# A change to a kernel

A Trainium2 kernel in Tile. Each change is traced through the code before it is run; then its result is given, and at the end why.

## The inputs

From the reference program:

~~~python
D_MODEL = 2048
BATCH = 1
SEQ = 256
DEPTH = 2
HEAD_DIM = 128
MIX_WIDTH = D_MODEL
GDN_HEADS = MIX_WIDTH // (2 * HEAD_DIM)
GDN_WIDTH = GDN_HEADS * HEAD_DIM
LRU_WIDTH = MIX_WIDTH - GDN_WIDTH
LRU_BLOCK = HEAD_DIM
LRU_BLOCKS = LRU_WIDTH // LRU_BLOCK
FOX_HEADS = MIX_WIDTH // (2 * HEAD_DIM)
FOX_WIDTH = FOX_HEADS * HEAD_DIM
MOBA_HEADS = (MIX_WIDTH - FOX_WIDTH) // HEAD_DIM
MOBA_WIDTH = MOBA_HEADS * HEAD_DIM
CONV_WIDTH = 4
GDN_CHUNK = 64
LRU_C = 8.0
FOX_Q_BLOCK = 128
MOBA_BLOCK = 256
MOBA_TOPK = 3
MOBA_Q_CHUNK = 16
ROPE_THETA = 500000.0
ROPE_DIM = HEAD_DIM // 4
D_FF = ((8 * D_MODEL + 3 * 256 - 1) // (3 * 256)) * 256
NORM_EPS = 1e-6
N_EVEN = (DEPTH + 1) // 2
N_ODD = DEPTH // 2
AB_SIZES = (GDN_WIDTH, GDN_WIDTH, GDN_WIDTH, GDN_WIDTH, GDN_HEADS, GDN_HEADS, LRU_WIDTH, LRU_WIDTH)
AB_IN = 4 * GDN_WIDTH + 2 * GDN_HEADS + 2 * LRU_WIDTH
CD_SIZES = (FOX_WIDTH, FOX_WIDTH, FOX_WIDTH, FOX_HEADS, MOBA_WIDTH, MOBA_WIDTH, MOBA_WIDTH)
~~~

The reference program's inputs, by name, type and shape:

~~~text
x: float32 [1, 256, 2048]
ab_norm: float32 [1, 2048]
ab_w_in: float32 [1, 2048, 6160]
ab_conv_qkv: float32 [1, 4, 3072]
ab_a_log: float32 [1, 8]
ab_dt_bias: float32 [1, 8]
ab_out_norm: float32 [1, 128]
ab_lru_conv_w: float32 [1, 4, 1024]
ab_lru_conv_b: float32 [1, 1024]
ab_lru_wa: float32 [1, 8, 128, 128]
ab_lru_ba: float32 [1, 1024]
ab_lru_wx: float32 [1, 8, 128, 128]
ab_lru_bx: float32 [1, 1024]
ab_lru_lambda: float32 [1, 1024]
ab_w_out: float32 [1, 2048, 2048]
cd_norm: float32 [1, 2048]
cd_w_in: float32 [1, 2048, 6152]
cd_f_bias: float32 [1, 8]
cd_w_out: float32 [1, 2048, 2048]
ffn_norm: float32 [2, 2048]
ffn_w_gate: float32 [2, 2048, 5632]
ffn_w_up: float32 [2, 2048, 5632]
ffn_w_down: float32 [2, 5632, 2048]
final_norm: float32 [2048]
~~~

## The kernel

This version passes the check below. Parts that the changes do not touch are left out, as marked.

~~~python
import concourse.bass as bass
from concourse import mybir
from concourse.mybir import dt
F32, F32R, I32 = dt.float32, dt.float32r, dt.int32
AF = mybir.ActivationFunctionType
ALU = mybir.AluOpType
AX = mybir.AxisListType
PSUM = bass.MemoryType.PSUM
D = 2048
T = 256
NK = D // 128
NH = 8
FF = 5632
NJ = FF // 128
NB = FF // 512
EPS = 1e-6
SCALE = 128 ** -0.5
_COLS = [("n0", 16), ("n1", 16), ("n2", 16), ("n3", 16), ("cq", 96), ("cl", 32), ("clb", 8),
         ("lba", 8), ("lbx", 8), ("lam", 8), ("on", 1), ("alog", 8), ("dtb", 8), ("fb", 8)]
COL, _o = {}, 0
for _n, _w in _COLS:
    COL[_n] = (_o, _o + _w)
    _o += _w
NCOL = _o
_TABS = [("ident", 128), ("e16", 16), ("e8", 8), ("ones", 128), ("vm", 128), ("u", 128), ("mz", 128), ("mneg", 128), ("mb", 128),
         ("ml", 32), ("i16", 16), ("half", 2)]
TAB, _o = {}, 0
for _n, _w in _TABS:
    TAB[_n] = (_o, _o + _w)
    _o += _w
NTAB = _o
NTAB0 = 152
HB = 8
class Phase:
    def tile(self, *a, **k):
        return self.pool.tile(*a, **k)
def body(tc, A, out):
    nc = tc.nc
    PE, S, V, G = nc.tensor, nc.scalar, nc.vector, nc.gpsimd
    from contextlib import ExitStack
    es = ExitStack()
    pool = lambda name, bufs, **kw: es.enter_context(tc.tile_pool(name=name, bufs=bufs, **kw))
    cst = pool("cst", 1)
    res = pool("res", 1)
    wr = pool("wr", 3)
    wh = pool("wh", 4)
    wl = pool("wl", 3)
    acc = pool("acc", 4, space=PSUM)
    msp = pool("msp", 4, space=PSUM)
    mx, ogp = Phase(), Phase()
    loads, more = [0], []
    def phase(mixer):
        st = ExitStack()
        sub = lambda name, bufs: st.enter_context(tc.tile_pool(name=name, bufs=bufs))
        ogp.pool = sub("og" if mixer else "hid", 3 if mixer else 1)
        mx.pool = sub("mx" if mixer else "fx", 1)
        more[:] = [] if mixer else [1]
        return st
    def ms(shape, name):
        return msp.tile(shape, F32, tag="ms", name=name)
    h = res.tile([128, 2, D], F32, name="h")
    X = res.tile([128, NK, 2, T], F32R, name="X", tag="X")
    tab = cst.tile([128, NTAB], F32, name="tab")
    col = cst.tile([128, NCOL], F32, name="col")
    nc.sync.dma_start(col[:, 0:16], A["col"][:, 0:16])
    with tc.tile_pool(name="warm", bufs=1) as wp:
        wz = wp.tile([128, 256], F32, name="wz")
        V.memset(wz, 0.0)
        S.activation(wz[:, 0:1], wz[:, 1:2], AF.Copy)
        Pz = ms([128, 256], "Pz")
        for _ in range(11):
            PE.matmul(Pz, wz[:, 128:256], wz[:, 0:256], start=True, stop=True)
    tb = {n: tab[:, a:b] for n, (a, b) in TAB.items()}
    cl = {n: col[:, a:b] for n, (a, b) in COL.items()}
    def rsqrt(y, x, tmp):
        V.tensor_scalar(out=tmp.bitcast(I32), in0=x.bitcast(I32), scalar1=1, scalar2=None, op0=ALU.logical_shift_right)
        V.tensor_scalar(out=y.bitcast(I32), in0=tmp.bitcast(I32), scalar1=-1, scalar2=0x5F3759DF,
                        op0=ALU.mult, op1=ALU.add)
        for _ in range(3):
            V.tensor_tensor(out=tmp, in0=y, in1=y, op=ALU.mult)
            V.scalar_tensor_tensor(out=tmp, in0=tmp, scalar=-0.5, in1=x, op0=ALU.mult, op1=ALU.mult)
            V.scalar_tensor_tensor(out=y, in0=tmp, scalar=1.5, in1=y, op0=ALU.add, op1=ALU.mult)
    def log1p_exp_negabs(y, x, n, name):
        u = mx.tile([128, n], F32, name=name + "_u", tag="sm", bufs=12)
        z = mx.tile([128, n], F32, name=name + "_z", tag="sm", bufs=12)
        z2 = mx.tile([128, n], F32, name=name + "_z2", tag="sm", bufs=12)
        V.scalar_tensor_tensor(out=u, in0=x, scalar=-1.0, in1=x, op0=ALU.mult, op1=ALU.min)
        S.activation(u, u, AF.Exp)
        yield
        V.tensor_scalar_add(z, u, 2.0)
        V.reciprocal(z, z)
        V.tensor_tensor(out=z, in0=z, in1=u, op=ALU.mult)
        V.tensor_tensor(out=z2, in0=z, in1=z, op=ALU.mult)
        V.tensor_scalar(out=y, in0=z2, scalar1=2.0 / 19, scalar2=2.0 / 17, op0=ALU.mult, op1=ALU.add)
        for c in (15, 13, 11, 9, 7, 5, 3, 1):
            V.tensor_tensor(out=y, in0=y, in1=z2, op=ALU.mult)
            V.tensor_scalar_add(y, y, 2.0 / c)
        V.tensor_tensor(out=y, in0=y, in1=z, op=ALU.mult)
    tasks, done = [], set()
    count = [0]
    def start(gen, pace=2):
        if next(gen, tasks) is not tasks:
            tasks.append([count[0], gen, pace])
    def step(t):
        tasks.remove(t)
        if next(t[1], tasks) is not tasks:
            tasks.append([count[0], *t[1:]])
    def run(gen):
        while True:
            try:
                next(gen)
            except StopIteration as e:
                return e.value
    def need(what):
        while what not in done:
            step(tasks[0])
    def finish():
        while tasks:
            step(tasks[0])
    def tick():
        count[0] += 1
        n = 0
        for t in list(tasks):
            if count[0] - t[0] >= t[2] and n < 2:
                step(t)
                n += 1
    def load(src):
        loads[0] += 1
        if more and loads[0] % 4 == 0:
            raw = mx.tile([128, 1024], F32, name="raw4", tag="raw4", bufs=1)
        else:
            raw = wr.tile([128, 1024], F32, name="raw")
        nc.sync.dma_start(raw, src)
        return raw
    def split(raw):
        hi = wh.tile([128, 1024], F32R, name="whi")
        lo = wl.tile([128, 1024], F32R, name="wlo")
        S.copy(hi, raw)
        V.tensor_sub(lo, raw, hi.bitcast(F32))
        return hi, lo
    def unit(src):
        return split(load(src))
    def wstat(src, wide=False, mid=None):
        n = 2 if wide else 1
        P = acc.tile([128, n, T], F32, name="Pw", tag="acc")
        for u in range(2):
            hi, lo = (t.rearrange("p (k n) -> p k n", n=128) for t in unit(src[u]))
            for kk in range(8):
                k = 8 * u + kk
                if wide:
                    PE.matmul(P.rearrange("p a b -> p (a b)"), hi[:, kk], X[:, k].rearrange("p a b -> p (a b)"),
                              start=k == 0, stop=False)
                else:
                    PE.matmul(P[:, 0], hi[:, kk], X[:, k, 0], start=k == 0, stop=False)
                    PE.matmul(P[:, 0], hi[:, kk], X[:, k, 1], start=False, stop=False)
                PE.matmul(P[:, 0], lo[:, kk], X[:, k, 0], start=False, stop=k == NK - 1)
            if u == 1 and mid:
                mid()
            tick()
        return P if wide else P[:, 0]
    def first(srcs, w):
        xt = ogp.tile([128, NK, T], F32, name="xt", tag="og")
        Ps = [ms([128, T], "Pw") for _ in srcs]
        for q in range(4):
            ks, c = slice(4 * q, 4 * q + 4), slice(q % 2 * 512, q % 2 * 512 + 512)
            nc.sync.dma_start(xt[:, ks], A["xt"][:, ks])
            if q % 2 == 0:
                ws = [(wr.tile([128, 1024], F32, name="raw"), wh.tile([128, 1024], F32R, name="whi"),
                       wl.tile([128, 1024], F32R, name="wlo")) for _ in srcs]
            for i, (raw, _, _) in enumerate(ws):
                nc.sync.dma_start(raw[:, c], srcs[i][q // 2][:, c])
            if q == 0:
                nc.sync.dma_start(tab[:, 0:NTAB0], A["tab"][:, 0:NTAB0])
                nc.sync.dma_start(col[:, 16:], A["col"][:, 16:])
            for k in range(4 * q, 4 * q + 4):
                S.activation(X[:, k, 0], xt[:, k], AF.Copy, scale=w[:, k:k + 1])
                V.scalar_tensor_tensor(out=X[:, k, 1], in0=xt[:, k], scalar=w[:, k:k + 1], in1=X[:, k, 0].bitcast(F32),
                                       op0=ALU.mult, op1=ALU.subtract)
            for P, (raw, hi, lo) in zip(Ps, ws):
                S.copy(hi[:, c], raw[:, c])
                V.tensor_sub(lo[:, c], raw[:, c], hi[:, c].bitcast(F32))
                hi, lo = (t.rearrange("p (k n) -> p k n", n=128) for t in (hi, lo))
                for k in range(4 * q, 4 * q + 4):
                    PE.matmul(P, hi[:, k % 8], X[:, k, 0], start=k == 0, stop=False)
                    PE.matmul(P, hi[:, k % 8], X[:, k, 1], start=False, stop=False)
                    PE.matmul(P, lo[:, k % 8], X[:, k, 0], start=False, stop=k == NK - 1)
        return Ps
    def scaled(P, name, scale=1.0, tag="t1", bufs=5):
        a = mx.tile([128, T], F32, name=name, tag=tag, bufs=bufs)
        S.copy(a, P[:, 1])
        V.tensor_tensor(out=a, in0=P[:, 0], in1=a, op=ALU.add)
        if scale == 1.0:
            V.tensor_tensor(out=a, in0=a, in1=nrm["rb"], op=ALU.mult)
        else:
            V.scalar_tensor_tensor(out=a, in0=a, scalar=scale, in1=nrm["rb"], op0=ALU.mult, op1=ALU.mult)
        return a
    def xstat(xk, srcs, tail=0):
        Ps = [acc.tile([128, 512], F32, name=f"Px{t}", tag="acc") for t in range(2)]
        n = len(srcs) * 2
        held = []
        for u, src in enumerate(srcs):
            w = [t.rearrange("p (k n) -> p k n", n=512) for t in unit(src)]
            held.append((u, w))
            if u < len(srcs) - tail:
                todo, held = [(u, w, (0, 1))], []
            elif u < len(srcs) - 1:
                continue
            else:
                todo = [(*x, (t,)) for t in range(2) for x in held]
            for u1, (hi, lo), tt in todo:
                for kk in range(2):
                    k = 2 * u1 + kk
                    x = xk(k)
                    for t in tt:
                        ts = slice(t * 128, (t + 1) * 128)
                        PE.matmul(Ps[t], x[:, 0, ts], hi[:, kk], start=k == 0, stop=False)
                        PE.matmul(Ps[t], x[:, 0, ts], lo[:, kk], start=False, stop=False)
                        PE.matmul(Ps[t], x[:, 1, ts], hi[:, kk], start=False, stop=k == n - 1)
            tick()
        return Ps
    ssp = res.tile([128, 2, 4], F32, name="ssp")
    nrm = {}
    def sumsq(g, *ts):
        for t in ts or range(2):
            j = mx.tile([128, 512], F32, name="junk", tag="t2", bufs=4)
            S.activation(j, h[:, t, g * 512:(g + 1) * 512], AF.Square, accum_out=ssp[:, t, g:g + 1])
    def to_x(g, w, late=False):
        if late:
            yield
        for kt in range(4 * g, 4 * g + 4):
            P = ms([128, T], "Pt")
            for t in range(2):
                PE.transpose(P[:, t * 128:(t + 1) * 128], h[:, t, kt * 128:(kt + 1) * 128], tb["ident"])
            S.activation(X[:, kt, 0], P, AF.Copy, scale=w[:, kt:kt + 1])
            V.scalar_tensor_tensor(out=X[:, kt, 1], in0=P, scalar=w[:, kt:kt + 1], in1=X[:, kt, 0].bitcast(F32),
                                   op0=ALU.mult, op1=ALU.subtract)
    def rstd():
        x = mx.tile([128, 2], F32, name="rx", tag="sm", bufs=12)
        tmp = mx.tile([128, 2], F32, name="rt", tag="sm", bufs=12)
        rs = res.tile([128, 2], F32, name="rs", tag="rs", bufs=2)
        V.tensor_reduce(out=x, in_=ssp, axis=AX.X, op=ALU.add)
        V.tensor_scalar(out=x, in0=x, scalar1=1.0 / D, scalar2=EPS, op0=ALU.mult, op1=ALU.add)
        rsqrt(rs, x, tmp)
        nrm["rs"] = rs
    def rstd_rows():
        rs = nrm["rs"]
        dg = mx.tile([128, 2, 128], F32, name="dg", tag="t1", bufs=5)
        P = ms([128, 2, 128], "Prb")
        for t in range(2):
            V.tensor_scalar_mul(dg[:, t], tb["ident"], rs[:, t:t + 1])
            PE.matmul(P[:, t], tb["ones"], dg[:, t], start=True, stop=True)
        rb = res.tile([128, T], F32, name="rb", tag="rb", bufs=1)
        S.copy(rb, P.rearrange("p a b -> p (a b)"))
        nrm["rb"] = rb
    def out_proj(xk, srcs4, then=None, tail=0):
        for g in range(4):
            Ps = xstat(xk, srcs4(g), tail if g == 3 else 0)
            for t in range(2):
                hs = h[:, t, g * 512:(g + 1) * 512]
                V.tensor_tensor(out=hs, in0=Ps[t], in1=hs, op=ALU.add)
            if then:
                then(g)
    def norm_then(w):
        def f(g):
            sumsq(g)
            start(to_x(g, w, late=True))
            if g == 3:
                finish()
        return f
    def total(a, b, name):
        t = mx.tile([128, 1024], F32, name=name, tag="T", bufs=3)
        V.tensor_tensor(out=t, in0=a, in1=b, op=ALU.add)
        hi = mx.tile([128, 1024], F32R, name="thi", tag="thi", bufs=2)
        lo = mx.tile([128, 1024], F32R, name="tlo", tag="tlo", bufs=2)
        S.copy(hi, t)
        V.tensor_sub(lo, t, hi.bitcast(F32))
        return t, (hi, lo)
    def combine(x4):
        f = mx.tile([128, 4, T], F32, name="cf", tag="cf", bufs=1)
        c = mx.tile([128, 4, 2, 128], F32, name="cc4", tag="cc4", bufs=1)
        r = mx.tile([128, 2, 4, 2, 128], F32R, name="comb", tag="comb", bufs=2)
        V.tensor_tensor(out=f, in0=x4[:, :, 0].bitcast(F32), in1=x4[:, :, 1].bitcast(F32), op=ALU.add)
        a11, a21, a12, a22 = (f[:, 2 * j:2 * j + 2, t * 128:(t + 1) * 128] for j in range(2) for t in range(2))
        for i, (x, y) in enumerate(((a21, a22), (a21, a11), (a22, c[:, 1]), (a12, c[:, 2]))):
            V.tensor_tensor(out=c[:, i], in0=x, in1=y, op=ALU.subtract)
        S.copy(r[:, 0], c)
        V.tensor_tensor(out=r[:, 1], in0=c, in1=r[:, 0].bitcast(F32), op=ALU.subtract)
        return r
    class Bank:
        def __init__(self, t, n):
            self.t, self.n, self.i = t, n, 0
        def add(self, A, B):
            hi, lo = (t.rearrange("p (k n) -> p k n", n=512) for t in B)
            for kk in range(2):
                xh, xl = A(kk)
                PE.matmul(self.t, xh, hi[:, kk], start=self.i == kk == 0, stop=False)
                PE.matmul(self.t, xh, lo[:, kk], start=False, stop=False)
                PE.matmul(self.t, xl, hi[:, kk], start=False, stop=kk == 1 and self.i == self.n - 1)
            self.i += 1
    def block(src, x, comb, nd, hooks, tail=0):
        plain = [(i, u) for m in range(nd) if m not in comb for u in (2 * m, 2 * m + 1) for i in range(2)]
        n, ns = len(plain) // 2, len(comb)
        F = [[Bank(acc.tile([128, 512], F32, name=f"F{t}{i}", tag="acc"), n + (ns if t * i == 0 else 0)) for i in range(2)]
             for t in range(2)]
        M = [Bank(ms([128, 512], f"M{j}"), ns) for j in range(4)]
        def xs(k, t):
            return [x(k)[:, j, t * 128:(t + 1) * 128] for j in range(2)]
        def seven(m):
            c = comb[m]()
            cx = lambda i: lambda kk: [c[:, j, i, kk] for j in range(2)]
            q = lambda j, t: lambda kk: xs(4 * m + 2 * j + kk, t)
            b11 = load(src(0, 2 * m))
            M[0].add(q(0, 0), split(b11))
            yield
            b12 = load(src(1, 2 * m))
            t, w = total(b11, b12, "T1")
            M[1].add(cx(0), w)
            yield
            b22 = load(src(1, 2 * m + 1))
            F[0][1].add(cx(3), split(b22))
            yield
            M[3].add(cx(1), total(b12, b22, "T3")[1])
            yield
            t, w = total(t, b22, "T2")
            M[2].add(cx(2), w)
            yield
            b21 = load(src(0, 2 * m + 1))
            F[0][0].add(q(1, 0), split(b21))
            yield
            F[1][0].add(q(1, 1), total(t, b21, "T4")[1])
            yield
        def ends():
            c1, v, w5, w7 = (mx.tile([128, 512], F32, name=f"e{i}", tag=f"e{i}", bufs=1) for i in range(4))
            S.copy(c1, M[0].t)
            for o, a, b, op in ((v, M[2], c1, ALU.subtract), (w5, M[1], v, ALU.add), (v, M[3], v, ALU.add), (w7, M[3], w5, ALU.add)):
                V.tensor_tensor(out=o, in0=a.t, in1=b, op=op)
            return [[c1, w5], [v, w7]]
        sevens = [s for m in comb for s in [seven(m)] for _ in range(7)]
        lead, trail = 2, 3 if nd > 3 else 2
        gaps = max(len(plain) - lead - trail, 1)
        held, e, k = [], None, 0
        for j, (i, u) in enumerate(plain):
            if j in hooks:
                hooks[j]()
            w = unit(src(i, u))
            held.append((i, u, w))
            if j < len(plain) - tail:
                todo, held = [(*held[0], (0, 1))], []
            elif j < len(plain) - 1:
                continue
            else:
                todo = [(*y, (t,)) for t in range(2) for y in held]
            for i1, u1, w1, tt in todo:
                for t in tt:
                    F[t][i1].add(lambda kk: xs(2 * u1 + kk, t), w1)
            tick()
            while k < len(sevens) and k < (j - lead + 2) * len(sevens) // gaps:
                next(sevens[k])
                k += 1
                if k == len(sevens):
                    e = ends()
        return [[y.t for y in f] for f in F], e
    def ffn(L, then, fin=None):
        gu, dn = A[f"gu{L}"], A[f"dn{L}"]
        todo, cx, ch = [], {}, {}
        def turn():
            hid, j, t, a = todo.pop(0)
            P = ms([128, 4, 128], "Ph")
            for i in range(4):
                PE.transpose(P[:, i], a[:, i * 128:(i + 1) * 128], tb["ident"])
            d = hid[:, 4 * j:4 * j + 4, :, t * 128:(t + 1) * 128]
            S.copy(d[:, :, 0], P)
            V.tensor_tensor(out=d[:, :, 1], in0=P, in1=d[:, :, 0].bitcast(F32), op=ALU.subtract)
        b = 0
        for piece in (4, 4, 3):
            hid = ogp.tile([128, 16, 2, T], F32R, name="hid", tag="hid")
            for j in range(piece):
                hooks = {2: turn, 3: turn} if todo else {}
                if b == 0:
                    hooks[1] = lambda: cx.update({0: combine(X[:, 0:4])})
                    hooks[8] = rstd
                if j == 1:
                    hooks[5] = lambda: ch.update({0: combine(hid[:, 0:4])})
                F, e = block(lambda i, u: gu[b, u, i], lambda k: X[:, k], {0: lambda: cx[0]}, 4, hooks)
                a = [mx.tile([128, 512], F32, name=f"fa{t}", tag="fa", bufs=4) for t in range(2)]
                for t in range(2):
                    r = nrm["rs"][:, t:t + 1]
                    V.tensor_tensor(out=a[t], in0=F[t][0], in1=e[t][0], op=(ALU.add, ALU.subtract)[t])
                    S.activation(a[t], a[t], AF.Silu, scale=r)
                for t in range(2):
                    r = nrm["rs"][:, t:t + 1]
                    V.tensor_tensor(out=e[t][1], in0=F[t][1], in1=e[t][1], op=ALU.add)
                    V.scalar_tensor_tensor(out=a[t], in0=e[t][1], scalar=r, in1=a[t], op0=ALU.mult, op1=ALU.mult)
                    todo.append((hid, j, t, a[t]))
                b += 1
            u0 = 2 * (b - piece)
            for p in range(2):
                end = b == NB and p == 1
                F, e = block(lambda i, u: dn[2 * p + i, u0 + u], lambda k: hid[:, k], {0: lambda: ch[0]}, piece,
                             {2: turn, 3: turn} if todo else {}, 3 if end and fin else 0)
                hs = [[h[:, t, (2 * p + i) * 512:(2 * p + i + 1) * 512] for i in range(2)] for t in range(2)]
                for t in range(2):
                    for i in range(2):
                        V.tensor_tensor(out=e[t][i], in0=hs[t][i], in1=e[t][i], op=ALU.subtract if t > i else ALU.add)
                for t in range(2):
                    for i in range(2):
                        V.tensor_tensor(out=hs[t][i], in0=F[t][i], in1=e[t][i], op=ALU.add)
                    if end and fin:
                        fin(t)
                if b == NB and not (end and fin):
                    then(2 * p)
                    then(2 * p + 1)
    def small_proj(src, n):
        raw = mx.tile([128, NK, n], F32, name="sraw", tag="t1", bufs=5)
        nc.sync.dma_start(raw, src)
        w = mx.tile([128, NK, 2, n], F32R, name="sw2", tag="t2", bufs=4)
        S.copy(w[:, :, 0], raw)
        V.tensor_sub(w[:, :, 1], raw, w[:, :, 0].bitcast(F32))
        P = ms([2 * n, 2 * T], "Ps")
        for k in range(NK):
            PE.matmul(P, w[:, k].rearrange("p a b -> p (a b)"), X[:, k].rearrange("p a b -> p (a b)"),
                      start=k == 0, stop=k == NK - 1)
        sp = mx.tile([2 * n, 2, T], F32, name="sp", tag="t2", bufs=4)
        S.copy(sp.rearrange("p a b -> p (a b)"), P)
        yield
        Q = ms([128, 2, n], "Psq")
        e = tb[f"e{n}"][0:2 * n]
        for t in range(2):
            for i in range(2):
                PE.matmul(Q[:, t], sp[:, i, t * 128:(t + 1) * 128], e, start=i == 0, stop=i == 1)
        o = mx.tile([128, 2, n], F32, name="so", tag="so", bufs=1)
        for t in range(2):
            V.tensor_scalar_mul(o[:, t], Q[:, t], nrm["rs"][:, t:t + 1])
        return o
    def conv(P, w, bias=None):
        x = mx.tile([128, T], F32, name="cx", tag="cx", bufs=1)
        V.tensor_tensor(out=x, in0=P, in1=nrm["rb"], op=ALU.mult)
        c = mx.tile([128, T], F32, name="cv", tag="cv", bufs=4)
        if bias is None:
            S.activation(c, x, AF.Copy, scale=w[:, 3:4])
        else:
            S.activation(c, x, AF.Identity, scale=w[:, 3:4], bias=bias)
        for i in range(1, 4):
            V.scalar_tensor_tensor(out=c[:, i:], in0=x[:, 0:T - i], scalar=w[:, 3 - i:4 - i], in1=c[:, i:],
                                   op0=ALU.mult, op1=ALU.add)
        return c
    def mixer0():
        W = A["w0w"]
        beta = mx.tile([128, 2, NH], F32, name="beta")
        gg = mx.tile([128, 2, NH], F32, name="gg")
        eG = mx.tile([128, 2, 2, NH], F32, name="eG")
        neG = mx.tile([128, NH], F32, name="neG")
        def gates():
            yield
            ba = yield from small_proj(A["w0s"], 16)
            S.activation(beta, ba[:, :, 0:NH], AF.Sigmoid)
            ea = mx.tile([128, NH], F32, name="ea")
            S.activation(ea, cl["alog"], AF.Exp)
            xa = mx.tile([128, 2, NH], F32, name="xa", tag="sm", bufs=12)
            for t in range(2):
                V.tensor_tensor(out=xa[:, t], in0=ba[:, t, NH:], in1=cl["dtb"], op=ALU.add)
            xaf, ggf = (t.rearrange("p a b -> p (a b)") for t in (xa, gg))
            yield from log1p_exp_negabs(ggf, xaf, 16, "sp")
            V.scalar_tensor_tensor(out=ggf, in0=xaf, scalar=0.0, in1=ggf, op0=ALU.max, op1=ALU.add)
            for t in range(2):
                V.scalar_tensor_tensor(out=gg[:, t], in0=gg[:, t], scalar=-1.0, in1=ea, op0=ALU.mult, op1=ALU.mult)
            for _ in range(3):
                yield
            Pc = ms([128, 2, 16], "Pcum")
            PE.matmul(Pc[:, 0], tb["u"], ggf, start=True, stop=True)
            PE.matmul(Pc[:, 1], tb["vm"], ggf, start=True, stop=True)
            S.activation(eG.rearrange("p a b c -> p a (b c)"), Pc, AF.Exp)
            V.tensor_scalar_mul(neG, eG[:, 0, 1], -1.0)
            done.add("gates")
        c8 = mx.tile([128, 8], F32, name="c8")
        def lru_rate():
            nl = mx.tile([128, 16], F32, name="nl", tag="nl", bufs=1)[:, 0:8]
            V.tensor_scalar_mul(nl, cl["lam"], -1.0)
            yield from log1p_exp_negabs(c8, nl, 8, "sl")
            V.scalar_tensor_tensor(out=c8, in0=nl, scalar=0.0, in1=c8, op0=ALU.max, op1=ALU.add)
            V.tensor_scalar_mul(c8, c8, 8.0)
            done.add("rate")
        lsc = []
        HS = mx.tile([128, 8, T], F32, name="HS", tag="hs", bufs=1)
        def lru_tile(n, P, lw):
            R, XI = lsc[0][:, 0], lsc[0][:, 1]
            xc = conv(P, cl["cl"][:, 4 * n:4 * n + 4], cl["clb"][:, n:n + 1])
            yield
            Pg = ms([128, 2, T], "Pgate")
            PE.matmul(Pg[:, 0], lw[:, 0], xc, start=True, stop=True)
            PE.matmul(Pg[:, 1], lw[:, 1], xc, start=True, stop=True)
            S.activation(R[:, n], Pg[:, 0], AF.Sigmoid, bias=cl["lba"][:, n:n + 1])
            S.activation(XI[:, n], Pg[:, 1], AF.Sigmoid, bias=cl["lbx"][:, n:n + 1])
            V.tensor_scalar_mul(R[:, n], R[:, n], c8[:, n:n + 1])
            V.tensor_tensor(out=XI[:, n], in0=XI[:, n], in1=xc, op=ALU.mult)
            done.add(f"lru{n}")
        def lru_scan():
            while not all(f"lru{n}" in done for n in range(8)):
                yield
            yield
            R, XI = lsc[0][:, 0], lsc[0][:, 1]
            halves = [(slice(None), slice(None), slice(a, a + 128)) for a in (0, 128)]
            for b in halves:
                S.activation(HS[b], R[b], AF.Tanh)
                yield
            for b in halves:
                S.activation(R[b], R[b], AF.Exp, scale=-1.0)
                yield
            for n in range(0, 10, 2):
                if n < 8:
                    a2 = mx.tile([128, 2, T], F32, name="a2", tag="t2", bufs=4)
                    S.activation(a2, R[:, n:n + 2], AF.Square)
                if n:
                    V.scalar_tensor_tensor(out=HS[:, n - 2:n], in0=b2, scalar=1.0, in1=HS[:, n - 2:n], op0=ALU.add, op1=ALU.mult)
                b2 = a2
                yield
            for b in halves:
                S.activation(HS[b], HS[b], AF.Sqrt)
                yield
            for n in range(0, 10, 2):
                if n < 8:
                    V.tensor_tensor(out=XI[:, n:n + 2], in0=XI[:, n:n + 2], in1=HS[:, n:n + 2], op=ALU.mult)
                if n:
                    for m in (n - 2, n - 1):
                        V.tensor_tensor_scan(out=HS[:, m], data0=R[:, m], data1=XI[:, m], initial=0.0,
                                             op0=ALU.mult, op1=ALU.add)
                        done.add(f"hs{m}")
                yield
        heads, mats, cols = {}, {}, {}
        def head_conv(hd, i, P, dst):
            c = conv(P, cl["cq"][:, 4 * (8 * i + hd):4 * (8 * i + hd) + 4])
            if dst is None:
                S.activation(c, c, AF.Silu)
                return c
            for ch in range(2):
                S.activation(dst[ch], c[:, ch * 128:(ch + 1) * 128], AF.Silu)
        def head_task(hd, qk, c):
            gr, hh = divmod(hd, 4)
            while "gates" not in done:
                yield
            sq = mx.tile([128, 2, 2, 128], F32, name="sq", tag="t2", bufs=4)
            vg = mx.tile([128, 2, 128], F32, name="vg", tag="t1", bufs=5)
            for ch in range(2):
                S.activation(sq[:, ch], qk[ch], AF.Square)
                V.tensor_scalar_mul(vg[:, ch], tb["vm"], gg[:, ch, hd:hd + 1])
            yield
            Pss = ms([128, 2, 2], "Pss")
            for ch in range(2):
                for which in range(2):
                    PE.matmul(Pss[:, which, ch:ch + 1], sq[:, ch, which], tb["ones"][:, 0:1], start=True, stop=True)
            Pd = ms([128, 2, 128], "Pd")
            for ch in range(2):
                PE.matmul(Pd[:, ch], vg[:, ch], tb["u"], start=True, stop=True)
            dec = mx.tile([128, 2, 128], F32, name="dec", tag="t1", bufs=5)
            S.activation(dec, Pd, AF.Exp)
            V.tensor_tensor(out=dec, in0=dec, in1=tb["u"].unsqueeze(1).to_broadcast([128, 2, 128]), op=ALU.mult)
            x = mx.tile([128, 2, 2], F32, name="ssx", tag="sm", bufs=12)
            tmp = mx.tile([128, 2, 2], F32, name="sst", tag="sm", bufs=12)
            r = mx.tile([128, 2, 2], F32, name="ssr", tag="sm", bufs=12)
            V.tensor_scalar_add(x, Pss, EPS)
            rsqrt(r, x, tmp)
            if hh == 0:
                cols[gr] = mx.tile([128, 4, 2, 4], F32, name="cc", tag="cc", bufs=2)
            cc = cols[gr][:, :, :, hh]
            V.tensor_scalar_mul(cc[:, 0], r[:, 1], SCALE)
            V.tensor_tensor(out=cc[:, 2], in0=x[:, 0], in1=r[:, 0], op=ALU.mult)
            V.tensor_tensor(out=r[:, 1], in0=r[:, 0], in1=r[:, 0], op=ALU.mult)
            V.tensor_tensor(out=cc[:, 1], in0=r[:, 1], in1=beta[:, :, hd], op=ALU.mult)
            V.tensor_tensor(out=cc[:, 3], in0=cc[:, 1], in1=eG[:, 1, :, hd], op=ALU.mult)
            yield
            vt = mx.tile([128, 2, 128], F32, name="vt", tag="vt", bufs=HB)
            kt = mx.tile([128, 128], F32, name="kt", tag="kt", bufs=HB)
            Pv = ms([128, 3, 128], "Pvt")
            for ch in range(2):
                PE.transpose(Pv[:, ch], c[:, ch * 128:(ch + 1) * 128], tb["ident"])
            PE.transpose(Pv[:, 2], qk[0][:, 0], tb["ident"])
            for ch in range(2):
                S.activation(vt[:, ch], Pv[:, ch], AF.Copy, scale=cc[:, 2, ch:ch + 1])
            S.activation(kt, Pv[:, 2], AF.Copy, scale=cc[:, 3, 0:1])
            heads[hd] = (qk[1], vt, kt)
            if hh == 0:
                mats[gr] = ogp.tile([128, 4, 8, 128], F32, name="gsc", tag="og")
                G.memset(mats[gr][:, 3], 0.0)
            CA, Cb = mats[gr][:, 0:2], mats[gr][:, 2]
            Pk = ms([128, 2, 2, 128], "Pkk")
            for ch in range(2):
                PE.matmul(Pk[:, ch].rearrange("p a b -> p (a b)"), qk[ch][:, 0],
# ... lines 588 to 595 left out
        def group_task(gr):
# ... lines 597 to 601 left out
            Xi = mx.tile([128, 8, 32], F32, name="Xi", tag="xi", bufs=1)
            Vc = mx.tile([128, 8, 32], F32, name="Vc", tag="t1", bufs=5)
            L = mx.tile([128, 8, 16], F32, name="L16", tag="l16", bufs=3)
            Xs = mx.tile([128, 8, 16], F32, name="X16", tag="l16", bufs=3)
            tmp = mx.tile([128, 8, 16], F32, name="tmp16", tag="l16", bufs=3)
            def to_px():
                for q in range(4):
                    s = slice(32 * q, 32 * q + 32)
                    V.transpose(out=Px[s, :, s], in_=Xi[s])
# ... lines 611 to 617 left out
            for l in range(1, 15):
# ... lines 619 to 622 left out
                V.tensor_tensor(out=Xs[:, :, 0:n], in0=Xs[:, :, 0:n], in1=tmp[:, :, 0:n], op=ALU.subtract)
                if l % 2 == 0 and l < 14:
                    yield
            for i in range(2):
# ... lines 627 to 635 left out
            V1 = mx.tile([128, 8, 32], F32, name="V1", tag="t1", bufs=5)
# ... lines 637 to 646 left out
            V1 = mx.tile([128, 8, 32], F32, name="V3", tag="t1", bufs=5)
# ... lines 648 to 662 left out
            for ch in range(2):
                z = [heads[hd][1][:, ch] for hd in hds]
                yield
                if ch == 1:
                    zt = mx.tile([128, 4, 128], F32, name="zv", tag="t2", bufs=4)
# ... lines 668 to 678 left out
                y = mx.tile([128, 4, 128], F32, name="y", tag="t2", bufs=4)
# ... lines 680 to 682 left out
                c1 = mx.tile([128, 4, 128], F32, name="c1", tag="t2", bufs=4)
# ... lines 684 to 692 left out
                if ch == 0:
                    PS = ms([128, 4, 128], "PS")
                    for hh, hd in enumerate(hds):
                        PE.matmul(PS[:, hh], heads[hd][2], y[:, hh], start=True, stop=True)
                    Sst = mx.tile([128, 4, 128], F32, name="Sst", tag="Sst", bufs=1)
# ... lines 698 to 701 left out
                o = mx.tile([128, 4, 128], F32, name="orw", tag="orw", bufs=2)
# ... lines 703 to 714 left out
            so = mx.tile([128, 2, 4], F32, name="sso", tag="sm", bufs=12)
            for ch, o in enumerate(outs):
                for hh in range(4):
                    j = mx.tile([128, 128], F32, name="junk2", tag="t2", bufs=4)
                    S.activation(j, o[:, hh], AF.Square, accum_out=so[:, ch, hh:hh + 1])
            yield
            r2 = mx.tile([128, 2, 4], F32, name="rq4b", tag="sm", bufs=12)
            r3 = mx.tile([128, 2, 4], F32, name="rq4c", tag="sm", bufs=12)
# ... lines 723 to 732 left out
            if gr == 0:
                mats["O"] = ogp.tile([128, 8, 2, T], F32R, name="Od", tag="og")
            yield
            for ch, o in enumerate(outs):
                PT = ms([128, 4, 128], "PT")
# ... lines 738 to 741 left out
                V.scalar_tensor_tensor(out=d[:, :, 1], in0=PT, scalar=cl["on"][:, 0:1], in1=d[:, :, 0].bitcast(F32),
                                       op0=ALU.mult, op1=ALU.subtract)
            done.add(f"group{gr}")
        def zproj(zg):
            Ps = xstat(lambda k: X[:, k], [A["w0x"][zg, u] for u in range(8)])
            if zg == 1:
                need("group0")
            zsil = mx.tile([128, 2, 512], F32, name="zsil", tag="zs", bufs=1)
            for t in range(2):
                S.activation(zsil[:, t], Ps[t], AF.Silu, scale=nrm["rs"][:, t:t + 1])
            zs[zg] = zsil
        waiting, qks = [], []
        def convs(n):
            for hd, which, P in [waiting.pop(0) for _ in waiting[:n]]:
                c = head_conv(hd, (1, 0, 2)[which], P, [q[:, which] for q in qks[hd]] if which < 2 else None)
                if which == 2:
                    start(head_task(hd, qks[hd], c))
        def ready():
            rstd_rows()
            start(gates())
        for hd in range(NH):
            qks.append([mx.tile([128, 2, 128], F32, name=f"qk{ch}", tag=f"qk{ch}", bufs=(4, HB)[ch]) for ch in range(2)])
# ... lines 764 to 766 left out
            for which in range(3):
                early = hd == 1 and which < 2
                waiting.append((hd, which, wstat(W[16 + 3 * hd + which], mid=ready if early and which else None)))
                if early and which == 0:
                    for g in range(4):
                        nc.sync.dma_start(h[:, :, g * 512:(g + 1) * 512], A["x"][:, :, g * 512:(g + 1) * 512])
# ... lines 773 to 782 left out
        lsc.append(ogp.tile([128, 2, 8, T], F32, name="lsc", tag="og"))
        for n in range(8):
            lw = mx.tile([128, 2, 128], F32, name="lw", tag="t1", bufs=5)
# ... lines 786 to 790 left out
        Ol = ogp.tile([128, 8, 2, T], F32R, name="Ol", tag="og")
# ... lines 792 to 798 left out
        wo = A["wo0"]
        out_proj(lambda k: Ol[:, k], lambda g: [wo[g, 4 + u] for u in range(4)])
        finish()
        Od = mats["O"]
        out_proj(lambda k: Od[:, k], lambda g: [wo[g, u] for u in range(4)], norm_then(cl["n1"]))
    def mixer1():
        W = A["w1w"]
        lf = mx.tile([128, 2, NH], F32, name="lf")
        nf = mx.tile([8, 2, T], F32R, name="nf", tag="Sst", bufs=1)
        def forget():
            ff = yield from small_proj(A["w1s"], 8)
            xf = mx.tile([128, 2, NH], F32, name="xf", tag="nl", bufs=1)
# ... lines 811 to 824 left out
        rope = mx.tile([32, 2, T], F32, name="rope", tag="zs", bufs=1)
        nc.sync.dma_start(rope, A["rope"])
        vv = ogp.tile([128, 2, 2, 1024], F32, name="vv", tag="og")
        Of = ogp.tile([128, 8, 2, T], F32R, name="Of", tag="og")
        Om = ogp.tile([128, 8, 2, T], F32R, name="Om", tag="og")
        def values(i):
            for g in range(2):
                Ps = xstat(lambda k: X[:, k], [A["w1x"][2 * i + g, u] for u in range(8)])
                if i == g == 0:
                    rstd()
                    start(forget())
                for t in range(2):
                    V.tensor_scalar_mul(vv[:, i, t, g * 512:(g + 1) * 512], Ps[t], nrm["rs"][:, t:t + 1])
        def attend(i, hd, q, k, O):
            if i == 0:
                sel = mx.tile([8, 128], F32R, name="sel", tag="kt", bufs=HB)
# ... lines 841 to 849 left out
            p = mx.tile([128, 3, 128], F32, name="pr", tag="t2", bufs=4)
            m = mx.tile([128, 2], F32, name="mxx", tag="sm", bufs=12)
            s = mx.tile([128, 2], F32, name="sxx", tag="sm", bufs=12)
# ... lines 853 to 864 left out
            PT = ms([128, 3, 128], "PpT")
            for b in range(3):
                PE.transpose(PT[:, b], p[:, b], tb["ident"])
            pt = mx.tile([128, 3, 128], F32, name="pt", tag="t2", bufs=4)
# ... lines 869 to 877 left out
        def qk_head(i, hd):
            r = []
            for which in range(2):
                t = scaled(wstat(W[16 * i + 2 * hd + which], True), "qkt", SCALE if which == 0 else 1.0, "vt", HB)
                if i == 1:
                    sw = mx.tile([32, T], F32, name="sw", tag="t1", bufs=5)
                    V.stream_shuffle(sw, t[0:32], rot)
                    V.tensor_tensor(out=sw, in0=sw, in1=rope[:, 1], op=ALU.mult)
                    V.tensor_tensor(out=t[0:32], in0=t[0:32], in1=rope[:, 0], op=ALU.mult)
                    V.tensor_tensor(out=t[0:32], in0=t[0:32], in1=sw, op=ALU.add)
                r.append(t)
            return r
# ... lines 890 to 897 left out
        wo = A["wo1"]
        out_proj(lambda k: Of[:, k], lambda g: [wo[g, u] for u in range(4)])
        finish()
        out_proj(lambda k: Om[:, k], lambda g: [wo[g, 4 + u] for u in range(4)], norm_then(cl["n3"]))
    with phase(True):
        mixer0()
# ... lines 904 to 909 left out
    def first_half(g):
        if g == 0:
            fo.append(res.tile([128, 3, D], F32, name="fin", tag="X"))
            nc.sync.dma_start(fo[0][:, 2], A["fw"].to_broadcast([128, D]))
        sumsq(g)
        for t in range(2):
            V.tensor_tensor(out=fo[0][:, t, cs[g]], in0=h[:, t, cs[g]], in1=fo[0][:, 2, cs[g]], op=ALU.mult)
        if g == 1:
            V.tensor_reduce(out=part, in_=ssp[:, :, 0:2], axis=AX.X, op=ALU.add)
            V.tensor_scalar(out=part, in0=part, scalar1=1.0 / D, scalar2=EPS, op0=ALU.mult, op1=ALU.add)
            S.activation(pre, part, AF.Sqrt)
# ... lines 921 to 939 left out
    part, pre, xf, yf, zf = (res.tile([128, 2], F32, name=f"fin{i}") for i in range(5))
# ... lines 941 to 943 left out
def layout(inputs):
    import numpy as np
    I = {k: np.asarray(v) for k, v in inputs.items()}
    f = np.float32
    ca = np.ascontiguousarray
    def wtiles(w, cols):
        return ca(np.stack([w[:, c:c + 128].reshape(-1, 128, 128).reshape(2, 8, 128, 128).transpose(0, 2, 1, 3).reshape(2, 128, -1)
                            for c in cols]))
    def xgroups(w, cols):
        return ca(np.stack([w[:, c:c + 512].reshape(-1, 2, 128, 512).transpose(0, 2, 1, 3).reshape(-1, 128, 1024)
                            for c in cols]))
# ... lines 955 to 972 left out
    for L, n in ((0, "ab_w_out"), (1, "cd_w_out")):
        r[f"wo{L}"] = xgroups(I[n][0], [512 * g for g in range(4)])
        gw, uw, dw = I["ffn_w_gate"][L], I["ffn_w_up"][L], I["ffn_w_down"][L]
        r[f"gu{L}"] = ca(np.stack([xgroups(w, [512 * b for b in range(NB)]) for w in (gw, uw)], 2))
        r[f"dn{L}"] = xgroups(dw, [512 * g for g in range(4)])
    r["lruw"] = ca(np.stack([I["ab_lru_wa"][0], I["ab_lru_wx"][0]]).transpose(1, 2, 0, 3))
    r["fw"] = I["final_norm"].reshape(1, D)
    feat = lambda v: v.reshape(-1, 128).T
    rep = lambda v: np.repeat(v.reshape(1, -1), 128, 0)
    taps = lambda w: w.reshape(4, -1, 128).transpose(2, 1, 0).reshape(128, -1)
    parts = dict(n0=feat(I["ab_norm"][0]), n1=feat(I["ffn_norm"][0]), n2=feat(I["cd_norm"][0]), n3=feat(I["ffn_norm"][1]),
                 cq=taps(I["ab_conv_qkv"][0]), cl=taps(I["ab_lru_conv_w"][0]), clb=feat(I["ab_lru_conv_b"][0]),
# ... lines 985 to 1005 left out
def kernel(**inputs):
# ... lines 1007 to 1012 left out
    A = {n: nc.dram_tensor(f"in_{n}", a.shape, dt.from_np(a.dtype), kind="ExternalInput").ap() for n, a in arrays.items()}
    out = nc.dram_tensor("out_h", (128, 2, D), F32, kind="ExternalOutput").ap()
# ... lines 1015 to 1019 left out
~~~

## The check

Each version is built for the chip and then run in the instruction-level simulator with its race detector on. The run must end, and the outputs must be finite and agree with the reference within bounds. A version can fail by a data race, a semaphore race, a deadlock, NaN or inf, wrong values, a read of memory that it has not written, or a refusal by the build. The simulator fills memory that was never written with NaN and refuses most reads of bytes that still belong to an earlier tile. Tile gives a tile its slot at its first write; tiles of one tag take their slots in the order in which the code first writes them, while other ready work may be reordered; a deadlock over slots is found when the kernel is built.

## Change 1, to the kernel above

~~~diff
--- before.py
+++ after.py
@@ -222,7 +222,7 @@
     nrm = {}
     def sumsq(g, *ts):
         for t in ts or range(2):
-            j = mx.tile([128, 512], F32, name="junk", tag="t2", bufs=4)
+            j = mx.tile([128, 512], F32, name="junk", tag="t2", bufs=2 if more else 4)
             S.activation(j, h[:, t, g * 512:(g + 1) * 512], AF.Square, accum_out=ssp[:, t, g:g + 1])
     def to_x(g, w, late=False):
         if late:
@@ -276,9 +276,9 @@
         V.tensor_sub(lo, t, hi.bitcast(F32))
         return t, (hi, lo)
     def combine(x4):
-        f = mx.tile([128, 4, T], F32, name="cf", tag="cf", bufs=1)
-        c = mx.tile([128, 4, 2, 128], F32, name="cc4", tag="cc4", bufs=1)
-        r = mx.tile([128, 2, 4, 2, 128], F32R, name="comb", tag="comb", bufs=2)
+        f = mx.tile([128, 4, T], F32, name="cf", tag="T", bufs=3)
+        c = mx.tile([128, 4, 2, 128], F32, name="cc4", tag="T", bufs=3)
+        r = mx.tile([128, 2, 4, 2, 128], F32R, name="comb", tag="comb", bufs=3)
         V.tensor_tensor(out=f, in0=x4[:, :, 0].bitcast(F32), in1=x4[:, :, 1].bitcast(F32), op=ALU.add)
         a11, a21, a12, a22 = (f[:, 2 * j:2 * j + 2, t * 128:(t + 1) * 128] for j in range(2) for t in range(2))
         for i, (x, y) in enumerate(((a21, a22), (a21, a11), (a22, c[:, 1]), (a12, c[:, 2]))):
@@ -335,8 +335,9 @@
             for o, a, b, op in ((v, M[2], c1, ALU.subtract), (w5, M[1], v, ALU.add), (v, M[3], v, ALU.add), (w7, M[3], w5, ALU.add)):
                 V.tensor_tensor(out=o, in0=a.t, in1=b, op=op)
             return [[c1, w5], [v, w7]]
-        sevens = [s for m in comb for s in [seven(m)] for _ in range(7)]
-        lead, trail = 2, 3 if nd > 3 else 2
+        two = [seven(m) for m in comb]
+        sevens = [two[i] for i in ((0,) * 7 if ns == 1 else (0, 0, 1, 0, 1, 0, 1, 0, 1, 0, 1, 0, 1, 1))]
+        lead, trail = 2, 3 if ns == 1 and nd > 3 else 2
         gaps = max(len(plain) - lead - trail, 1)
         held, e, k = [], None, 0
         for j, (i, u) in enumerate(plain):
@@ -381,8 +382,10 @@
                     hooks[8] = rstd
                 if j == 1:
                     hooks[5] = lambda: ch.update({0: combine(hid[:, 0:4])})
-                F, e = block(lambda i, u: gu[b, u, i], lambda k: X[:, k], {0: lambda: cx[0]}, 4, hooks)
-                a = [mx.tile([128, 512], F32, name=f"fa{t}", tag="fa", bufs=4) for t in range(2)]
+                if b == 1:
+                    hooks[0] = lambda: cx.update({1: combine(X[:, 4:8])})
+                F, e = block(lambda i, u: gu[b, u, i], lambda k: X[:, k], {m: lambda m=m: cx[m] for m in range(1 + b % 2)}, 4, hooks)
+                a = [mx.tile([128, 512], F32, name=f"fa{t}", tag="fa", bufs=2) for t in range(2)]
                 for t in range(2):
                     r = nrm["rs"][:, t:t + 1]
                     V.tensor_tensor(out=a[t], in0=F[t][0], in1=e[t][0], op=(ALU.add, ALU.subtract)[t])
~~~

### Trace

1. The diff, hunk by hunk.
- `sumsq`: "junk" in tag `t2` gets `bufs=2 if more else 4`, so 2 in an FFN phase.
- `combine`: `cf` and `cc4` move from their own tags to tag `T` (bufs 3), and `comb` goes from 2 to 3 slots.
- `block`: `two` holds one generator per entry of `comb`, and `sevens` interleaves them when `ns` is 2. `trail` is 3 only for `ns == 1 and nd > 3`.
- `ffn`: `hooks[0]` at b = 1 builds `cx[1]` from `X[:, 4:8]`. Gate/up blocks with odd b use m = 0 and 1, and `fa` drops from 4 slots to 2.

2. Space. Per partition, `cf` and `cc4` give back 4 KiB each, `comb` adds 8 KiB, `fa` gives back 4 KiB and "junk" 4 KiB. The total shrinks by 8 KiB, so space is no issue.

3. `t2` and `fa`. The "junk" tile is written by one activation and read by nothing printed, so two slots suffice. A block's two `fa` tiles are read by `turn` at hooks 2 and 3 of the next block (the down block after the last j of a piece), and the next pair is written only after that block. At most two are live, which two slots hold.

4. Names and indices. `cx[1]` is set at j = 0 of b = 1, and `comb[m]()` runs at the first `next` of `seven(1)`, at j >= 1. The lambda binds `m=m`. `seven(1)` reads `xs(4 * m + 2 * j + kk, t)`, k = 4..7, and weight rows u = 2, 3. `plain` excludes exactly those rows, leaving u = 4..7. `comb` live at b = 1: `cx[0]`, `cx[1]` and `ch[0]` from hook 5, three tiles in three slots. A later `ch` (b = 5, 9) follows the down blocks that read the older one. This closes.

5. Bank counts for ns = 2, nd = 4. `plain` has 8 entries, so n = 4; `F[0][0]`, `F[0][1]` and `F[1][0]` expect 6 adds and `F[1][1]` 4. Each seven adds one to each of the first three, and plain units add 4 to every bank. Every `M` bank gets 2 adds with n = 2. `self.i == kk == 0` gives `start` only on the first add of the bank, so the second seven accumulates. The formulas in `ends` are linear in the products, so summing over m keeps the values right.

6. Pacing. `gaps` = 8 - 2 - 2 = 4, and the bound is j * 14 // 4: 0, 3, 7, 10, 14 for j = 0..4. The order has seven entries of each generator, matching the seven yields. Writing A for m = 0 and B for m = 1: j = 1 runs A1 A2 B1; j = 2 runs A3 B2 A4 B3; j = 3 runs A5 B4 A6; j = 4 runs B5 A7 B6 B7. Hooks 2, 3 and 5 all lie below 8.

7. PSUM slots. Do four `M` tiles and `Ph` exceed four `ms` slots? M0 and M1 are first written at j = 1, `Ph` at the start of j = 2, M3 later at j = 2, the second `Ph` at the start of j = 3, and M2 in A5 after it. Each `Ph` is freed by its own copy and subtract, which wait on no `M`. At most four are live.

8. Tag `T` in an odd block. Code order of first writes: T1 (A2), T1' (B2), T3 (A4), T2 (A5), T3' (B4), T2' (B5), T4 (A7), T4' (B7). T2 reads T1 while T1 and T1' are live; T3's slot is freed by its split, and slots come from a free pool, so T2 has a place. The same holds for T2', T4 and T4'. `combine` at hook 0 runs when no seven is active, and at hook 5 all 14 steps are done. No cycle lies inside `T` alone.

9. Raw slots. `load` gives every fourth load to `raw4` (one slot) and the rest to `raw` in `wr` (three slots). Loads of an odd block, numbered: 1 p0, 2 p1, 3 b11, 4 b12, 5 b11', 6 p2, 7 b22, 8 b12', 9 b22', 10 p3, and so on. Last readers: b11 by T1, b12 by T3, b11' by T1', b22 by T2. T1' is `total(b11, b12, "T1")` of B, so it needs b12'.

10. Which positions fall to `raw4`? The count before the FFN is a sum of pairs from `wstat` and of 8 or 4 from `xstat`; `first` does not use `load`. Block b = 0 makes 12 + 4 = 16 loads. On the printed callers the count at b = 1 is therefore even, and `raw4` takes positions 2, 6, 10 or positions 4, 8, 12. The left-out mixer lines could alter this only with an odd number of direct loads.

11. Case 2, 6, 10: p1, p2 and p3 go to `raw4`. The `raw` order is p0, b11, b12, b11', b22, b12'. When b22 takes the slot of b11 (free after T1), the three slots hold b12, b11' and b22. Now b12' needs one.
- b11' is freed by T1', which reads b12' itself.
- b22 is freed by T2, which reads it at A5, after T3.
- b12 is freed by T3 = b12 + b22 (A4).

Can T3 run early, since both inputs are loaded? It writes a tile of tag `T`, and first writes of one tag go in code order: T1' at B2 precedes T3 at A4. T3 waits for T1', T1' for b12', b12' for a slot, and the slot for T3. The cycle closes.

12. Case 4, 8, 12: b12 holds the single `raw4` slot and b12' also needs `raw4`. b12 is freed only by T3, again behind T1' in tag `T`, and T1' needs b12'. The same cycle results.

13. Only an odd count would escape: with b11 and b22 in `raw4`, or b11' and b22', the three `raw` slots suffice. In the earlier single seven, b12 is freed by T3 with no other `T` tile waiting on a load in between, so no such cycle existed; interleaving B2 before A4 created it.

14. Forecast. Values, bank counts, PSUM slots and space hold up. The fault met first is the slot cycle between b12', T1' and T3 in the first two-group block, b = 1 of the first FFN. It follows for either even load count and does not depend on timing. The build should find a deadlock. The remaining doubt is the load count of the left-out mixer lines.

Verdict before the run: it deadlocks (chance of passing: 9 in 100).

### Result

The version deadlocked.

~~~text
DeadlockException: Deadlock detected!
Tile fin_19984 (needed by I-19985, InstDMACopy from kernel.py::916) is waiting for a slot of tag 'X' of pool 'res' (bufs=1); all of that tag's slots are held by X_77.
Tile raw_5623 (needed by I-5624, InstDMACopy from kernel.py::133) is waiting for a slot of tag 'raw' (without tag= or offset=, a tile's tag is its name) of pool 'wr' (bufs=3); all of that tag's slots are held by raw_5560, raw_5574, raw_5611.
Tile raw4_5807 (needed by I-5808, InstDMACopy from kernel.py::133) is waiting for a slot of tag 'raw4' (without tag= or offset=, a tile's tag is its name) of pool 'fx' (bufs=1); all of that tag's slots are held by raw4_5668.
If the tiles on a line above must be live at the same time, raise bufs= for their tag or give some of them another tag.
  line 1018, in kernel: with _tile.TileContext(nc) as tc:
~~~

## Trying a fix

Step 11 found this cycle: raw_5623 is b12', kept out by b12 (raw_5560), b11' (raw_5574) and b22 (raw_5611). A repair must put T3, which frees b12, ahead of B2 in code order. The raw4 and fin waits are downstream.

~~~diff
--- before.py
+++ after.py
@@ -337,5 +337,5 @@
             return [[c1, w5], [v, w7]]
         two = [seven(m) for m in comb]
-        sevens = [two[i] for i in ((0,) * 7 if ns == 1 else (0, 0, 1, 0, 1, 0, 1, 0, 1, 0, 1, 0, 1, 1))]
+        sevens = [two[i] for i in ((0,) * 7 if ns == 1 else (0, 0, 1, 0, 0, 1, 1, 0, 1, 0, 1, 0, 1, 1))]
         lead, trail = 2, 3 if ns == 1 and nd > 3 else 2
         gaps = max(len(plain) - lead - trail, 1)
~~~

With A4 before B2, T3 needs only loaded tiles and frees b12 for b12'; T1' then frees b11' for b22', and T2 and T3' precede b21. Tag T still holds at most three tiles. The swap stays inside j = 2, so M2 still follows the second Ph and four PSUM slots suffice. Counts, sums and space are unchanged. Either even load count closes; the remaining risk is a fault that the deadlock hid. Chance of passing: 88 in 100.

The patched version passed the check.

The run confirms that the new order builds and passes, though not on a chip. The patch cures the fault: it gives up only the old place of B2 before A4, and the interleaving stays. "A repair must put T3" first is too strong: in the case that the messages show, a fourth slot for `raw` would also let b12' load, at 4 KiB per partition in every phase. That was not tried, and whether every phase has the room was not counted. The messages show the load count only for the failing block, so the patched order is not shown to have run with the other even count.

## Why change 1 failed

The rule that decides the case is the check's: tiles of one tag are first written in code order, so a tile of tag `T` whose inputs are ready still waits behind one whose input is not. Before the change one seven ran per block, and its T3 had no `T` tile ahead of it that waited on a later load.

On a chip. The build stops while the instructions are being ordered, so no program exists and nothing reaches a chip.

The trace in hindsight. The forecast was right, and steps 9 and 11 decided it. Step 10 leaned on left-out mixer lines for the parity of the load count. The ids settle that doubt for the failing block: counted through the code, raw4_5668 fits load 10 and raw4_5807 load 14, so the case was 2, 6, 10. Step 12's other case and step 13's odd counts are not shown by the run. Step 4 words one point wrongly: in an odd block `plain` leaves out rows u = 0 to 3, those of both sevens, and not exactly u = 2, 3. The rows that it leaves, u = 4..7, and step 5's count of 8 entries are right. Step 8 clears tag `T` on its own, which stands beside a cycle that runs through `T` and `raw` together. Step 7's count still matters in the patched version: A5 stays after the second `Ph`.

To carry over. When two generators that share a slot-limited load tag and a result tag are interleaved, list the first writes of both tags in code order and check whether a held load is freed only by a result queued behind one that needs the waiting load.
